# A change to a kernel

A Trainium2 kernel in raw Bass. Each change is traced through the code before it is run; then its result is given, and at the end why.

## The inputs

From the reference program:

~~~python
D_MODEL = 1024
BATCH = 1
SEQ = 512
DEPTH = 2
CHUNK = 64
N_A_LAYERS = DEPTH // 2
N_B_LAYERS = DEPTH - N_A_LAYERS
A_WIDTH = 2 * D_MODEL
A_GROUP_LEN = 128
A_HEAD_CH = 128
A_HEADS = A_WIDTH // A_HEAD_CH
B_HEAD_DIM = 64
B_HEADS = D_MODEL // B_HEAD_DIM
B_WIDTH = B_HEADS * B_HEAD_DIM
B_PREV_CHUNKS = 8
B_BAND = (B_PREV_CHUNKS + 1) * CHUNK
B_LEFT_PAD = B_PREV_CHUNKS * CHUNK
REL_CLIP = 256
N_REL = 2 * REL_CLIP + 1
EPS = 1e-6
NEG_INF = -1e30
DEPTH_2 = 1
HG_HEADS = 8
HG_DIM = 128
HG_WIDTH = HG_HEADS * HG_DIM
HG_CHUNK = 32
MLA_HEADS = 8
QK_NOPE = 128
QK_ROPE = 64
QK_DIM = QK_NOPE + QK_ROPE
V_DIM = 128
Q_LORA = 3 * D_MODEL // 8
KV_LORA = D_MODEL // 4
MLA_WIDTH = MLA_HEADS * V_DIM
Q_BLOCK = 128
ROPE_THETA = 10000.0
N_BRANCH = 2
IN_SPLITS = (HG_WIDTH, HG_WIDTH, HG_WIDTH, HG_WIDTH,
             Q_LORA, KV_LORA, QK_ROPE, MLA_WIDTH,
             N_BRANCH * D_MODEL)
IN_COLS = sum(IN_SPLITS)
_drawn_inputs = setup_inputs
def setup_inputs(seed=0):
    out = dict(first_inputs(seed))
    for name, value in second_inputs(seed + 1).items():
        if name != "x":
            out[name + "_2"] = value
    return out
def setup_inputs(seed=0):
    import zlib
    import numpy as np
    out = dict(_drawn_inputs(seed))
    spreads = {}
    factors = {'a_norm_g': 3.305,
     'a_ln_g': 8.0,
     'a_ln_b': 8.0,
     'kv_norm_g': 8.0,
     'b_norm_g': 8.0,
     'final_norm_g': 2.71,
     'norm_g_2': 5.962,
     'b_gate_2': 8.0,
     'lb_logits_2': 8.0,
     'hg_norm_g_2': 28.646,
     'q_a_g_2': 8.0,
     'kv_a_g_2': 8.0,
     'final_norm_g_2': 7.745}
    for name, (base, spread) in spreads.items():
        noise = np.random.default_rng([zlib.crc32(name.encode()), seed]).standard_normal(out[name].shape)
        drawn = base * np.exp(spread * noise) if base else spread * noise
        out[name] = __import__('jax').numpy.asarray(drawn.astype(out[name].dtype))
    for name, factor in factors.items():
        out[name] = (out[name] * factor).astype(out[name].dtype)
    return out
~~~

## The kernel

This version passes the check below. Parts that the changes do not touch are left out, as marked.

~~~python
from contextlib import ExitStack
import numpy as np
import concourse.bass as bass
from concourse import mybir
F32 = mybir.dt.float32
F32R = mybir.dt.float32r
U32 = mybir.dt.uint32
ALU = mybir.AluOpType
ACT = mybir.ActivationFunctionType
P = 128
S = 512
D = 1024
KT = D // P
TT = S // P
AW = 2048
AH = AW // P
BH, BD = 16, 64
# ... lines 18 to 25 left out
MH = 8
QL, KL = 3, 2
DN_BANK = (1, 0, 2, 5, 4)
W2B = (0, 1, 3, 2)
NOPE, ROPE = 128, 64
EPS = 1e-6
NEG = -1e30
SLAB = 1024
LOOKAHEAD = 3
def slab_order():
    order = [("v", n) for n in range(16)] + [("uz", n) for n in range(32)] + [("w1", n) for n in range(16)]
# ... lines 37 to 39 left out
    for h in range(HH):
        order += [("hq", h), ("hf", h)] + ([("mz", h - 1)] if h >= 1 else [])
        order += ([("hv", TT + n) for n in range(TT)] if h == 0 else []) + [("hz", h)]
    order += [("dn", 0), ("dn", 1), ("mz", HH - 1), ("dn", 2), ("dn", 3), ("dn", 4), ("dn", 5)]
    order += [("g0", 0), ("pa", 0)]
    for h in range(MH - 1):
        order += [("qk", h), ("g0", h + 1)] + ([("uv", h // 2)] if h % 2 == 0 else []) + [("pa", h + 1)]
    order += [("qk", MH - 1), ("g1", 0), ("g1", 1), ("g1", 2)]
    for m in range(KT):
        order += [("pb", m)] + ([("g1", m + 3)] if m + 3 < KT else [])
    return order + [("w3", n) for n in range(KT)]
ORDER = slab_order()
NSLAB = len(ORDER)
AT = {slab: n for n, slab in enumerate(ORDER)}
KEPT = [("w3", m) for m in range(KT // 2)]
RING = {slab: n for n, slab in enumerate(slab for slab in ORDER if slab not in KEPT)}
LOADS = [got for slab in RING for got in ([slab, ("w3", slab[1])] if slab in [("pb", m) for m in range(KT // 2)] else [slab])]
LD = {slab: n for n, slab in enumerate(LOADS)}
FREED = list(RING)
def slab_width(n):
    name, i = LOADS[n]
    if name == "qk":
        return (QL * (2 - i % 2) + KL) * P
    return KL * 2 * P if name == "uv" else SLAB
# ... lines 64 to 78 stand in the diff
KW = [S - P * k for k in range(TT)]
KO = [sum(KW[:k]) for k in range(TT)]
AB = (2 * S, 5 * S + 2 * P)
AK = ((0, S, 2 * S, S + KW[1]), (2 * P + S, 2 * P, 0, 2 * P + KW[1]))
AO = [(0, 2)] * (PAIRS - 1) + [(7, 2)]
AQ = [[AK[q][TT - 1 - t] for t in range(TT)] for q in range(2)]
class Steps:
    def __init__(self, sem, names, rounds=1, prime=0):
        self.sem, self.names, self.rounds, self.prime = sem, list(names), rounds, prime
        self.n, self.next = len(self.names), 0
        assert len(set(self.names)) == self.n
    def did(self, name):
        assert self.names[self.next % self.n] == name, (name, self.names[self.next % self.n])
        self.next += 1
        return self.sem
    def at(self, name, r=0):
# ... lines 95 to 101 stand in the diff
            return where.enter_context(nc.sbuf_tensor(name, shape, dt))
        def sem(name):
            return ctx.enter_context(nc.semaphore(name))
        vec = sb("vec", [P, NVEC], F32)
        cst = sb("cst", [P, 2 * P + 1], F32)
        ident, ones, eps = cst[:, 0:P], cst[:, P:2 * P], cst[:, 2 * P:2 * P + 1]
# ... lines 108 to 111 left out
        whi = sb("whi", [P, 4, SLAB], F32R)
        wlo = sb("wlo", [P, 4, SLAB], F32R)
        hhi = sb("hhi", [P, KT, S], F32R)
        hlo = sb("hlo", [P, KT, S], F32R)
        with ExitStack() as scope:
            x0 = sb("x0", [P, KT, S], F32, scope)
            mzg = sb("mzg", [P, KT, S], F32, scope)
        yhi = sb("yhi", [P, AH, S], F32R)
# ... lines 120 to 124 left out
        ylo = sb("ylo", [P, AH, S], F32R)
        rtok = sb("rtok", [P, 3, TT], F32)
        rt1 = sb("rt1", [P, 3, TT], F32)
        rt2 = sb("rt2", [P, 8, TT], F32)
        rt3 = sb("rt3", [P, 3, 2, TT], F32)
        g12 = sb("g12", [P, KT], F32)
        with ExitStack() as scope:
            x = sb("x", [P, KT, S], F32, scope)
            nsq = sb("nsq", [P, 2, S], F32, scope)
            nacc = sb("nacc", [P, S], F32, scope)
            nr = sb("nr", [P, 2, S], F32, scope)
            adiag = nr[:, 1, :]
            nfull = sb("nfull", [P, 3, S], F32, scope)
            bb = sb("bb", [P, AH, P], F32, scope)
            wt_all = sb("wt_all", [P, AH, P], F32, scope)
        with ExitStack() as scope:
# ... lines 141 to 143 left out
            diag = sb("diag", [P, 2, S], F32, scope)
# ... lines 145 to 202 left out
        with ExitStack() as scope:
            lhi = sb("lhi", [P, QL + KL, S], F32R, scope)
            llo = sb("llo", [P, QL + KL, S], F32R, scope)
            mcg = sb("mcg", [P, 2, S], F32, scope)
# ... lines 207 to 213 left out
            with ExitStack() as part:
# ... lines 215 to 220 left out
                mph = sb("mph", [P, SW], F32R, part)
                mpl = sb("mpl", [P, SW], F32R, part)
                msm = sb("msm", [P, 4, TT], F32, part)
# ... lines 224 to 230 stand in the diff
        bank = [banks[:, i * S:(i + 1) * S] for i in range(8)]
        raw_loaded = [sem("raw_loaded0"), sem("raw_loaded1")]
        hi_done = sem("hi_done")
        lo_done = sem("lo_done")
# ... lines 235 to 241 stand in the diff
        def steps(name, names, rounds=1, prime=0):
            s = Steps(sem(name), names, rounds, prime)
            all_steps.append(s)
            return s
        def numbered(name, n):
            return [f"{name}{i}" for i in range(n)]
# ... lines 248 to 256 left out
        nbP = steps("nb_pe", ["tok", "wide"])
        nbA = steps("nb_act", ["root"] + numbered("hi", 2 * KT))
        nbV = steps("nb_dve", ["mean", "inv", "diag", "full0"]
                    + [name for k in range(1, 2 * KT) for name in (f"full{k}", f"lo{k - 1}")] + [f"lo{2 * KT - 1}"])
        n2P = steps("n2_pe", ["tok", "wide"])
# ... lines 262 to 269 stand in the diff
        vaV = steps("va_dve", ["mask", "aggr", "eps", "inv", "shift"])
        uzP = steps("uz_pe", ["mix0", "mix1", "turn0", "turn1"], 8, prime=1)
        uzA = steps("uz_act", ["vhi", "whi", "u0", "u1", "mixed0", "mixed1", "z0", "z1"], 8, prime=1)
        uzV = steps("uz_dve", ["norm", "vlo", "wlo"] + [f"{n}{q}" for q in range(2)
                    for n in ("affine", "gate", "y", "yhi", "ylo")], 8, prime=1)
# ... lines 275 to 320 left out
        mtP = steps("mt_pe", ["t", "o"], MH)
        mtA = steps("mt_act", ["phi"], MH)
        mtV = steps("mt_dve", ["plo", "y", "yhi", "ylo"], MH)
        mcA = steps("mc_act", ["gate"], KT)
        mcV = steps("mc_dve", ["part"], KT)
# ... lines 326 to 341 stand in the diff
                    eng.sem_inc(s.sem, s.prime * s.n)
        def col(name, i=0):
# ... lines 344 to 346 left out
        def parts(slab):
            if slab in RING:
# ... lines 349 to 354 stand in the diff
            def table(q, head):
                rows = rel_tab[head, :, :]
                sp.dma_start(tab[:, q, 0:S - BD], rows[:, 0:S - BD]).then_inc(ld_tab[q], 16)
                sp.dma_start(tab[BD:P, q, S - BD:S], rows[BD:P, S - BD:S]).then_inc(ld_tab[q], 16)
            for n in range(NSLAB):
                width = slab_width(n)
                if n < TT:
                    sp.dma_start(x0[:, 2 * n:2 * n + 2, :], xt[:, 2 * n:2 * n + 2, :]).then_inc(ld_x[n], 16)
                for q in range(2):
                    if n == AT["av", 2]:
                        sp.wait_ge(st_rel, 16)
                        sp.wait_ge(atM.sem, atM.all())
                        table(q, q)
                    for i in range(PAIRS - 1):
                        if n == AT["az", i] + 7:
                            sp.wait_ge(asV.sem, asV.at(f"max{q}", i))
                            table(q, 2 * i + 2 + q)
                for m in range(KT):
                    if n == AT["pa", m] + 7:
                        sp.wait_ge(mcV.sem, mcV.at("part", m))
                        sp.dma_start(tk[m, :, :], mcg[:, m % 2, :]).then_inc(st_t[m % 2], 16)
                    if m < 2 and n == AT["qk", MH - 1] + 6 + m:
                        sp.wait_ge(slab_used, AT["qk", MH - 1] + 1)
                        sp.wait_ge(st_t[m % 2], 16 * (KT // 2))
                        sp.dma_start(mgt[:, m % 2, :], tk[m, :, :]).then_inc(ld_t[m % 2], 16)
                    if m >= 2 and RING.get(LOADS[n]) == RING["pb", m - 2] + 5:
                        sp.wait_ge(mgV.sem, mgV.at("sum", m - 2))
                        sp.dma_start(mgt[:, m % 2, :], tk[m, :, :]).then_inc(ld_t[m % 2], 16)
# ... lines 383 to 393 stand in the diff
                width = slab_width(n)
                pool.wait_ge(hi_done, n + 1)
                hi, lo = parts(LOADS[n])
                nc.gpsimd.tensor_tensor(lo[:, 0:width], raw[:, n % 2, 0:width], f32(hi[:, 0:width]),
                                        ALU.subtract).then_inc(lo_done, 1)
        @block.tensor
        def _(pe):
            prime(pe, [uzP])
            def mm3(dst, a, b, first, last):
                nc.tensor.matmul(dst, a[0], b[0], start=first, stop=False)
                nc.tensor.matmul(dst, a[1], b[0], start=False, stop=False)
                return nc.tensor.matmul(dst, a[0], b[1], start=False, stop=last)
            def slab(name, i, dst, rhs, first=True, last=True, between=None, tiles=None, offset=0, heads=None,
                     ks=range(KT)):
# ... lines 408 to 413 left out
                        pe.wait_ge(heads.sem, heads.at("ylo", k))
# ... lines 415 to 430 left out
            def mean_squares():
                pe.wait_ge(proV.sem, proV.at(f"acc{KT - 1}"))
                pe.wait_ge(proV.sem, proV.at("bb"))
                for t in range(TT):
                    tok = nc.tensor.matmul(bank[4][:, t:t + 1], acc0[:, t * P:(t + 1) * P], ones[:, 0:1], start=True,
# ... lines 436 to 447 left out
                        pe.wait_ge(proV.sem, proV.at("mean"))
                        pe.wait_ge(n0[2].sem, n0[2].at("mean"))
# ... lines 450 to 460 left out
            for i in range(0, 8):
# ... lines 462 to 470 left out
                pe.wait_ge(uzV.sem, uzV.at("wlo", i))
                for q in range(2):
                    pe.wait_ge(uzA.sem, uzA.at(f"mixed{q}", i - 1))
                    cols = slice(q * P, (q + 1) * P)
# ... lines 475 to 505 left out
                            pe.wait_ge(w1V.sem, w1V.at("lo", k))
# ... lines 507 to 519 left out
                            pe.wait_ge(w1V.sem, w1V.at("acc", KT - 1))
# ... lines 521 to 525 left out
                            pe.wait_ge(nbV.sem, nbV.at("diag"))
                            nc.tensor.matmul(bank[3], ones, adiag, start=True, stop=True).then_inc(nbP.did("wide"), 1)
# ... lines 528 to 575 left out
            pe.wait_ge(auV.sem, auV.at("ylo", PAIRS - 2))
# ... lines 577 to 609 left out
                        pe.wait_ge(n2V.sem, n2V.at("diag"))
                        nc.tensor.matmul(bank[3], ones, diag[:, 0, :], start=True, stop=True).then_inc(n2P.did("wide"), 1)
# ... lines 612 to 630 left out
                        pe.wait_ge(htV.sem, htV.at("diag", s - 1))
# ... lines 632 to 648 left out
                pe.wait_ge(hoA.sem, hoA.at("sq", u))
# ... lines 650 to 748 left out
                    pe.wait_ge(mcV.sem, mcV.at("part", r))
# ... lines 750 to 763 left out
            def ml_attended(s):
                pe.wait_ge(mtV.sem, mtV.at("plo", s))
                pe.wait_ge(mvV.sem, mvV.at("lo1", s // 2))
                cols = slice((s % 2) * P, (s % 2 + 1) * P)
# ... lines 768 to 771 left out
            def ml_values(p):
# ... lines 773 to 776 left out
                for t in range(TT):
                    cols = slice(t * P, (t + 1) * P)
# ... lines 779 to 783 left out
            def ml_scores(r):
                pe.wait_ge(mpV.sem, mpV.at("klo", r))
                pe.wait_ge(mrV.sem, mrV.at("lo1", r // 2))
                for t, (b, c) in enumerate([(5, QW[2]), (6, 0), (5, 0), (4, 0)]):
                    cols, keys, to = slice(t * P, (t + 1) * P), slice(0, QW[t]), bank[b][:, c:c + QW[t]]
# ... lines 789 to 794 left out
            for g, t in enumerate((0, QL)):
                for b in range(TT):
                    tok = nc.tensor.matmul(bank[6][:, g * TT + b:g * TT + b + 1], dsq[:, t, b * P:(b + 1) * P], ones[:, 0:1],
# ... lines 798 to 801 left out
            pe.wait_ge(dnV.sem, dnV.at("diag"))
            for g, b in enumerate((6, 3)):
                wide = nc.tensor.matmul(bank[b], ones, ddiag[:, g, :], start=True, stop=True)
# ... lines 805 to 808 left out
            for r in range(MH):
# ... lines 810 to 820 left out
                if r == 0:
                    pe.wait_ge(mcV.sem, mcV.at("part", 0))
                if r >= 1:
                    if r >= 2:
                        pe.wait_ge(mtV.sem, mtV.at("y", r - 2))
# ... lines 826 to 832 left out
                    slab("g1", 1, bank[2], h)
            ml_turned(MH - 1)
            pe.wait_ge(mgA.sem, mgA.at("gate", 0))
# ... lines 836 to 899 stand in the diff
            act.dma_start(cst[:, :], consts).then_inc(ld_vec, 16)
            prime(act, [uzA])
            cuts = iter(range(NSLAB))
            def cut():
                n = next(cuts, None)
                if n is None:
                    return
                width = slab_width(n)
                act.wait_ge(raw_loaded[n % 2], 16 * (n // 2 + 1))
                slab = LOADS[n]
                if slab in KEPT:
                    act.wait_ge(slab_used, AT["pa", KT - 1] + 1)
                elif RING[slab] >= 4:
                    act.wait_ge(slab_used, AT[FREED[RING[slab] - 4]] + 1)
                nc.scalar.activation(parts(slab)[0][:, 0:width], raw[:, n % 2, 0:width], ACT.Copy).then_inc(hi_done, 1)
            def used(name, i):
                act.wait_ge(slab_used, AT[name, i] + 1)
            act.wait_ge(ld_vec, 32)
            for j in range(TT):
                cut()
                act.wait_ge(ld_x[j], 16)
                for t in (2 * j, 2 * j + 1):
                    nc.scalar.activation(yhi[:, KT + t, :], x0[:, t, :], ACT.Copy,
                                         scale=col("a_g", t)).then_inc(proA.did(f"hi{t}"), 1)
# ... lines 924 to 933 left out
            act.wait_ge(proV.sem, proV.at("inv"))
            nc.scalar.activation(rtok[:, 2, :], rtok[:, 1, :], ACT.Sqrt).then_inc(proA.did("tok"), 1)
            act.wait_ge(n0[2].sem, n0[2].at("inv"))
            nc.scalar.activation(r0[:, 0, :], r0[:, 1, :], ACT.Sqrt).then_inc(n0[1].did("root"), 1)
            act.wait_ge(proA.sem, proA.at("tok"))
            for r in range(4):
# ... lines 940 to 947 left out
                for t in range(TT):
                    nc.scalar.activation(vraw[:, t, r * S:(r + 1) * S], bank[4 * (r % 2) + t], ACT.Gelu_apprx_tanh,
                                         scale=rtok[:, 2, t:t + 1]).then_inc(vA.did(f"gelu{t}"), 1)
# ... lines 951 to 956 left out
            act.wait_ge(vaV.sem, vaV.at("inv"))
# ... lines 958 to 969 left out
                act.wait_ge(uzV.sem, uzV.at("wlo", i))
# ... lines 971 to 990 left out
                    act.wait_ge(w1V.sem, w1V.at("acc", m - 2))
# ... lines 992 to 1037 left out
            act.wait_ge(nbV.sem, nbV.at("inv"))
# ... lines 1039 to 1103 left out
                    act.wait_ge(hoV.sem, hoV.at("ylo", u - 1))
# ... lines 1105 to 1217 left out
            act.wait_ge(dnV.sem, dnV.at("inv"))
# ... lines 1219 to 1229 left out
                    act.wait_ge(mgV.sem, mgV.at("lo", m - 2))
# ... lines 1231 to 1240 left out
            act.wait_ge(dnP.sem, dnP.at("wide"))
# ... lines 1242 to 1248 left out
            for r in range(MH):
# ... lines 1250 to 1259 left out
                if even:
                    act.wait_ge(mrV.sem, mrV.at("sum", p))
                    for q in range(2):
                        rows = slice(ROPE * q, ROPE * (q + 1))
# ... lines 1264 to 1270 left out
                if even:
                    used("uv", p)
                    if r >= 1:
                        act.wait_ge(mtP.sem, mtP.at("o", r - 1))
                    for b in range(2):
                        nc.scalar.activation(mv2[:, 0, 2 * b:2 * b + 2, :], bank[b].rearrange("p (t v) -> p t v", t=2),
                                             ACT.Copy).then_inc(mvA.did(f"hi{b}"), 1)
                    cut()
                act.wait_ge(msV.sem, msV.at("neg", r))
                for t in range(TT):
                    row = msc[:, QO[t]:QO[t] + QW[t]]
                    e = nc.scalar.activation(row, row, ACT.Exp, bias=msm[:, 1, t:t + 1], accum_out=msm[:, 2, t:t + 1])
                e.then_inc(msA.did("exp"), 1)
            gate1(1)
            cut()
            ml_probabilities(MH - 1)
# ... lines 1287 to 1292 stand in the diff
                if m + 2 < KT:
                    gate1(m + 2)
                cut()
# ... lines 1296 to 1317 stand in the diff
            prime(dve, [uzV])
            def used(name, i):
                dve.wait_ge(slab_used, AT[name, i] + 1)
            def add_square(v, t, name="acc"):
                if t == 0:
                    V.tensor_copy(nacc[:, :], nsq[:, 0, :]).then_inc(v.did(f"{name}0"), 1)
                else:
                    dve.wait_ge(v.sem, v.at(f"{name}{t - 1}"))
                    V.tensor_tensor(nacc[:, :], nacc[:, :], nsq[:, t % 2, :], ALU.add).then_inc(v.did(f"{name}{t}"), 1)
            def cols(name, n, first=0):
                return [vec[:, VEC[name] + first + t:VEC[name] + first + t + 1] for t in range(n)]
# ... lines 1329 to 1351 left out
            for n in range(AH):
                last = V.scalar_tensor_tensor(bb[:, n, :], bank[4 + n // 4][:, (n % 4) * P:(n % 4 + 1) * P],
                                              cols("ln_b", 1, n)[0], bb[:, n, :], ALU.mult, ALU.add)
            last.then_inc(proV.did("bb"), 1)
            dve.wait_ge(proP.sem, proP.at("tok"))
            V.tensor_scalar(rtok[:, 0, :], bank[4][:, 0:TT], 1.0 / D, EPS, ALU.mult, ALU.add).then_inc(proV.did("mean"), 1)
            dve.wait_ge(proV.sem, proV.at("mean"))
            V.reciprocal(rtok[:, 1, :], rtok[:, 0, :]).then_inc(proV.did("inv"), 1)
            dve.wait_ge(proP.sem, proP.at("ms"))
            V.tensor_scalar(r0[:, 0, :], bank[5], 1.0 / D, EPS, ALU.mult, ALU.add).then_inc(n0[2].did("mean"), 1)
            dve.wait_ge(n0[2].sem, n0[2].at("mean"))
# ... lines 1363 to 1368 left out
            V.tensor_tensor(lb[:, 2, :], lb[:, 1, :], lb[:, 0, :], ALU.mult).then_inc(proV.did("low"), 1)
            dve.wait_ge(proV.sem, proV.at("low"))
            V.tensor_scalar(lb[:, 3, :], lb[:, 2, :], -1.0, 1.0, ALU.mult, ALU.add).then_inc(proV.did("high"), 1)
# ... lines 1372 to 1376 left out
            dve.wait_ge(n0[1].sem, n0[1].at("root"))
# ... lines 1378 to 1400 left out
            dve.wait_ge(vaA.sem, vaA.at("root"))
# ... lines 1402 to 1414 left out
                dve.wait_ge(uzA.sem, uzA.at("whi", i))
                V.tensor_tensor(wtlo[:, :, :], wt[:, :, :], f32(wthi[:, :, :]), ALU.subtract).then_inc(uzV.did("wlo"), 1)
# ... lines 1417 to 1443 left out
                dve.wait_ge(w1A.sem, w1A.at("sq", m))
                if m == 0:
                    V.tensor_copy(nacc[:, :], nsq[:, 0, :]).then_inc(w1V.did("acc"), 1)
                else:
                    dve.wait_ge(w1V.sem, w1V.at("acc", m - 1))
                    V.tensor_tensor(nacc[:, :], nacc[:, :], nsq[:, m % 2, :], ALU.add).then_inc(w1V.did("acc"), 1)
                dve.wait_ge(w1A.sem, w1A.at("hi", m))
                V.scalar_tensor_tensor(hlo[:, m, :], x[:, m, :], cols("kv_g", KT)[m], f32(hhi[:, m, :]), ALU.mult,
                                       ALU.subtract).then_inc(w1V.did("lo"), 1)
            dve.wait_ge(nbP.sem, nbP.at("tok"))
            V.tensor_scalar(rt1[:, 0, :], bank[1][:, 0:TT], 1.0 / D, EPS, ALU.mult, ALU.add).then_inc(nbV.did("mean"), 1)
            dve.wait_ge(nbV.sem, nbV.at("mean"))
            V.reciprocal(rt1[:, 1, :], rt1[:, 0, :]).then_inc(nbV.did("inv"), 1)
            dve.wait_ge(nbA.sem, nbA.at("root"))
            V.tensor_tensor(adiag.rearrange("p (t n) -> p t n", n=P), ident.unsqueeze(1).to_broadcast([P, TT, P]),
                            rt1[:, 2, :].unsqueeze(2).to_broadcast([P, TT, P]), ALU.mult).then_inc(nbV.did("diag"), 1)
            dve.wait_ge(nbP.sem, nbP.at("wide"))
# ... lines 1461 to 1504 left out
                V.tensor_copy(hhi[:, i, :], ay[:, :]).then_inc(auV.did("yhi"), 1)
                dve.wait_ge(auV.sem, auV.at("yhi", i))
                V.tensor_tensor(hlo[:, i, :], ay[:, :], f32(hhi[:, i, :]), ALU.subtract).then_inc(auV.did("ylo"), 1)
# ... lines 1508 to 1546 left out
            V.tensor_tensor(g12[:, :], vec[:, VEC["fin1"]:VEC["fin1"] + KT], vec[:, VEC["n2_g"]:VEC["n2_g"] + KT],
                            ALU.mult).then_inc(w2V.did("gain"), 1)
# ... lines 1549 to 1555 left out
                    dve.wait_ge(w2A.sem, w2A.at(("sq" if name == "acc" else "sqg") + str(m)))
# ... lines 1557 to 1561 left out
            dve.wait_ge(n2P.sem, n2P.at("tok"))
            V.tensor_scalar(rt2[:, 0, :], bank[0][:, 0:TT], 1.0 / D, EPS, ALU.mult, ALU.add).then_inc(n2V.did("mean"), 1)
            dve.wait_ge(n2V.sem, n2V.at("mean"))
            V.reciprocal(rt2[:, 5, :], rt2[:, 0, :]).then_inc(n2V.did("inv"), 1)
            dve.wait_ge(n2V.sem, n2V.at("inv"))
            V.scalar_tensor_tensor(rt2[:, 1, :], bank[0][:, TT:2 * TT], 1.0 / D, rt2[:, 5, :], ALU.mult,
                                   ALU.mult).then_inc(n2V.did("part"), 1)
            dve.wait_ge(n2V.sem, n2V.at("part"))
# ... lines 1570 to 1574 left out
            dve.wait_ge(n2A.sem, n2A.at("root"))
            V.tensor_tensor(diag[:, 0, :].rearrange("p (t n) -> p t n", n=P), ident.unsqueeze(1).to_broadcast([P, TT, P]),
                            rt2[:, 6, :].unsqueeze(2).to_broadcast([P, TT, P]), ALU.mult).then_inc(n2V.did("diag"), 1)
            dve.wait_ge(n2P.sem, n2P.at("wide"))
# ... lines 1579 to 1603 left out
                dve.wait_ge(hoA.sem, hoA.at("root", u))
# ... lines 1605 to 1609 left out
                V.tensor_copy(yhi[:, u, :], ho[:, 0, :]).then_inc(hoV.did("yhi"), 1)
                dve.wait_ge(hoV.sem, hoV.at("yhi", u))
                V.tensor_tensor(ylo[:, u, :], ho[:, 0, :], f32(yhi[:, u, :]), ALU.subtract).then_inc(hoV.did("ylo"), 1)
# ... lines 1613 to 1616 left out
                dve.wait_ge(htP.sem, htP.at("diag", s))
# ... lines 1618 to 1706 left out
                V.tensor_tensor(mt1[:, 0, :], src, mm[:, 1, :], ALU.mult).then_inc(steps_.did("turn"), 1)
# ... lines 1708 to 1717 left out
            def ml_probabilities(s):
# ... lines 1719 to 1721 left out
                for b, c, n in ((4, 0, KW[0]), (5, KW[0], KW[1]), (6, KW[0] + KW[1], KW[2] + KW[3])):
                    last = V.tensor_tensor(mpl[:, c:c + n], bank[b][:, 0:n], f32(mph[:, c:c + n]), ALU.subtract)
# ... lines 1724 to 1729 left out
                V.tensor_copy(yhi[:, KT + s, :], mt1[:, 1, :]).then_inc(mtV.did("yhi"), 1)
                dve.wait_ge(mtV.sem, mtV.at("yhi", s))
# ... lines 1732 to 1741 left out
            dve.wait_ge(dnP.sem, dnP.at("tok"))
# ... lines 1743 to 1745 left out
            dve.wait_ge(dnV.sem, dnV.at("mean"))
# ... lines 1747 to 1749 left out
            dve.wait_ge(dnA.sem, dnA.at("root"))
# ... lines 1751 to 1765 left out
            for r in range(MH):
# ... lines 1767 to 1774 left out
                        dve.wait_ge(mtV.sem, mtV.at("ylo", r - 2))
# ... lines 1776 to 1780 left out
                if even:
                    for q in range(2):
                        of, to = slice(ROPE * q, ROPE * (q + 1)), slice(ROPE * (1 - q), ROPE * (2 - q))
# ... lines 1784 to 1803 left out
                V.reciprocal(msm[:, 3, :], msm[:, 2, :]).then_inc(msV.did("inv"), 1)
                dve.wait_ge(msV.sem, msV.at("inv", r))
# ... lines 1806 to 1808 left out
                last.then_inc(msV.did("p"), 1)
                if r < MH - 1:
# ... lines 1811 to 1826 stand in the diff
                used("pb", m)
                dve.wait_ge(mgA.sem, mgA.at("gate", m))
                V.tensor_tensor(mcg[:, m % 2, :], bank[m % 2], mcg[:, m % 2, :], ALU.mult).then_inc(mgV.did("b"), 1)
                dve.wait_ge(ld_t[m % 2], 16 * (m // 2 + 1))
                dve.wait_ge(mgV.sem, mgV.at("b", m))
                V.tensor_tensor(mcg[:, m % 2, :], mcg[:, m % 2, :], mgt[:, m % 2, :], ALU.add).then_inc(mgV.did("sum"), 1)
# ... lines 1833 to 1879 stand in the diff
    k, c = wm.shape
    a = wm.reshape(k // D, KT, P, c // P, P)
    return a.transpose(3, 0, 2, 1, 4).reshape(-1, P, SLAB)
# ... lines 1883 to 1888 left out
def _weights(i):
# ... lines 1890 to 1901 left out
    for h in range(MH):
        parts = [uq[h, :, :, :NOPE].reshape(P, -1)]
# ... lines 1904 to 1915 left out
def _tables():
    f = np.float32
    p, c = np.arange(P)[:, None], np.arange(S)[None, :]
    consts = np.concatenate([np.eye(P, dtype=f), np.ones((P, P), f), np.full((P, 1), EPS, f)], axis=1)
# ... lines 1920 to 1924 left out
    inv = f(10000.0) ** (-np.arange(0, ROPE, 2, dtype=f) / f(ROPE))
    ang = np.arange(S, dtype=f)[None, :] * inv[:, None]
    cos, sin = np.cos(ang), np.sin(ang)
    turn = np.concatenate([cos, cos, cos, cos])
    across = np.concatenate([sin, -sin, sin, -sin])
    return consts, np.concatenate([starts, causal, *cross], axis=1).astype(f), np.stack([later, turn, across], axis=1).astype(f)
def kernel(**inputs):
    import concourse.bacc as _bacc
    from concourse.bass_utils import run_bass_kernel_spmd as _run
    i = {name: np.asarray(a) for name, a in inputs.items()}
# ... lines 1935 to 1941 stand in the diff
        "xt": i["x"][0].T.reshape(KT, P, S).transpose(1, 0, 2),
        "w": _weights(i),
        "vecs": np.concatenate(vecs, axis=1),
# ... lines 1945 to 1950 stand in the diff
    nc = _bacc.Bacc("TRN2", target_bir_lowering=False, num_devices=1)
    args = [nc.dram_tensor(n, a.shape, F32, kind="ExternalInput").ap() for n, a in arrays.items()]
# ... lines 1953 to 1959 stand in the diff
~~~

## The check

Each version is built for the chip and then run in the instruction-level simulator with its race detector on. The run must end, and the outputs must be finite and agree with the reference within bounds. A version can fail by a data race, a semaphore race, a deadlock, NaN or inf, wrong values, a read of memory that it has not written, or a refusal by the build. The simulator fills memory that was never written with NaN and refuses most reads of bytes that still belong to an earlier tile.

## Change 1, to the kernel above

~~~diff
--- before.py
+++ after.py
@@ -64,15 +64,12 @@
 VEC, _at = {}, 0
 for _name, _cols in [("a_g", KT), ("ln_g", AH), ("ln_b", AH), ("kv_g", KT), ("b_g", KT), ("fin1", KT),
                      ("n2_g", KT), ("gate", 2 * KT), ("lb0", HH), ("lb1", HH), ("hg_g", 1), ("qa_g", QL),
-                     ("kva_g", KL), ("fin2", KT)]:
+                     ("kva_g", KL)]:
     VEC[_name] = _at
     _at += _cols
 NVEC = _at
-W3B = (2, 3, 0, 1)
-W3_ORDER = [(g, m) for g in range(2) for m in range(KT)]
-TOK_AT = 9
-OUT0 = [range(0), range(0, 2), range(2, 4), range(4, 6), range(6, 8), range(0)]
-HALF = [slice(S // 2 * g, S // 2 * (g + 1)) for g in range(2)]
+W3B = (2, 3, 4, 5, 6, 7, 0, 1)
+GROUPS = [(g, t) for g in range(2) for t in range(TT)]
 QW = [P * (q + 1) for q in range(TT)]
 QO = [sum(QW[:q]) for q in range(TT)]
 SW = sum(QW)
@@ -95,7 +92,7 @@
         return (r + self.prime) * self.n + (self.names.index(name) + 1)
     def all(self):
         return (self.rounds + self.prime) * self.n
-def build(nc, xt, w, vecs, ws, bs, relx, consts, masks_hg, masks_ml, xs, rel_tab, tk, out):
+def build(nc, xt, w, vecs, ws, bs, relx, fins, consts, masks_hg, masks_ml, xs, rel_tab, tk, out):
     ctx = ExitStack()
     with ctx:
         def sb(name, shape, dt, where=ctx):
@@ -224,7 +221,9 @@
         with ExitStack() as scope:
             sb("room_x2", [P, KT, S], F32, scope)
             mgt = sb("mgt", [P, 2, S], F32, scope)
-            sb("room_n", [P, 6, S], F32, scope)
+            fin1 = sb("fin1", [P, D], F32, scope)
+            sb("room_mcg", [P, 2, S], F32, scope)
+            fin2 = sb("fin2", [P, D], F32, scope)
             mgh = sb("mgh", [P, KT, S], F32R, scope)
             mgl = sb("mgl", [P, KT, S], F32R, scope)
         banks = ctx.enter_context(nc.psum_tensor("banks", [P, 8 * S], F32))
@@ -235,7 +234,7 @@
         slab_used = sem("slab_used")
         ld_vec, ld_ws, ld_bs, ld_wt = sem("ld_vec"), sem("ld_ws"), sem("ld_bs"), sem("ld_wt")
         ld_x = [sem(f"ld_x0_{p}") for p in range(KT // 2)]
-        ld_x1, ld_tab, ld_hm, ld_mm, ld_x3 = sem("ld_x1"), [sem("ld_tab0"), sem("ld_tab1")], sem("ld_hm"), sem("ld_mm"), sem("ld_x3")
+        ld_x1, ld_tab, ld_hm, ld_mm, ld_x3, ld_fin = sem("ld_x1"), [sem("ld_tab0"), sem("ld_tab1")], sem("ld_hm"), sem("ld_mm"), sem("ld_x3"), sem("ld_fin")
         st_x, st_rel, st_out = sem("st_x"), sem("st_rel"), sem("st_out")
         st_t, ld_t = [sem("st_t0"), sem("st_t1")], [sem("ld_t0"), sem("ld_t1")]
         all_steps = []
@@ -262,8 +261,8 @@
         n2A = steps("n2_act", ["root"] + numbered("hi", KT))
         n2V = steps("n2_dve", ["mean", "inv", "part", "eps", "inv2", "both", "diag", "full0"]
                     + [name for k in range(1, KT) for name in (f"full{k}", f"lo{k - 1}")] + [f"lo{KT - 1}"])
-        x3P = steps("x3_pe", ["wide"])
-        x3V = steps("x3_dve", ["diag"] + numbered("x", KT))
+        x3P = steps("x3_pe", ["turn0", "turn1"])
+        x3V = steps("x3_dve", numbered("x", KT))
         vA = steps("v_act", numbered("gelu", TT), 4)
         vV = steps("v_dve", numbered("stats", TT), 4)
         vaA = steps("va_act", ["root"])
@@ -326,16 +325,13 @@
         mgA = steps("mg_act", ["gate"], KT)
         mhA = steps("mh_act", ["hi"], KT)
         mgV = steps("mg_dve", ["b", "sum", "lo"], KT)
-        w3P = steps("w3_pe", numbered("m", KT) + ["tok0", "wide0", "tok1", "wide1"])
-        late = W3_ORDER[TOK_AT + 1:]
-        w3A = steps("w3_act", [f"sq{g}{m}" for g, m in W3_ORDER[:TOK_AT + 1]] + ["root0"]
-                    + [f"sq{g}{m}" for g, m in late] + ["root1"])
-        def sums(tiles):
-            return [name for g, m in tiles for name in ([f"x{g}{m}"] + ([f"acc{g}{m}"] if m < KT - 1 else []))]
-        w3V = steps("w3_dve", sums(W3_ORDER[:TOK_AT + 1]) + ["mean0", "inv0", "diag0"]
-                    + [name for j, tile in enumerate(late) for name in
-                       sums([tile]) + [f"out0{t}" for t in OUT0[j]]]
-                    + ["mean1", "inv1", "diag1"] + [f"out1{t}" for t in range(KT)])
+        w3P = steps("w3_pe", numbered("g", KT))
+        w3A = steps("w3_act", numbered("sq", TT)
+                    + [name for t in range(TT) for name in (f"sq{TT + t}", f"root{t}", f"low{t}")])
+        w3V = steps("w3_dve", ["x0"] + [name for t in range(1, TT) for name in (f"x{t}", f"gain{t - 1}")]
+                    + [f"x{TT}", f"gain{TT - 1}", "part"]
+                    + [name for t in range(TT) for name in
+                       ([f"x{TT + t}"] if t else []) + [f"mean{t}", f"inv{t}", f"high{t}"]])
         def prime(eng, those):
             for s in those:
                 if s.prime:
@@ -349,6 +345,8 @@
                 return whi[:, RING[slab] % 4, :], wlo[:, RING[slab] % 4, :]
             tiles = slice(2 * slab[1], 2 * slab[1] + 2)
             return [u[:, tiles, :].rearrange("p k n -> p (k n)") for u in (yhi, ylo)]
+        low_half = [u[:, 0:KT, :].rearrange("p (m j) n -> p m (j n)", j=2) for u in (yhi, ylo)]
+        w3_parts = (low_half, (whi, wlo))
         block = ctx.enter_context(nc.Block())
         @block.sync
         def _(sp):
@@ -383,11 +381,10 @@
                 if n >= 2:
                     sp.wait_ge(lo_done, n - 1)
                 sp.dma_start(raw[:, n % 2, 0:width], w[n, :, 0:width]).then_inc(raw_loaded[n % 2], 16)
-            for g in range(2):
-                for t in range(KT):
-                    sp.wait_ge(w3V.sem, w3V.at(f"out{g}{t}"))
-                    sp.dma_start(out[t, :, HALF[g]], x[:, t, HALF[g]]).then_inc(st_out, 16)
-            sp.wait_ge(st_out, 32 * KT)
+            for t in range(TT):
+                sp.wait_ge(w3V.sem, w3V.at(f"high{t}"))
+                sp.dma_start(out[t, :, S:D], x[:, TT + t, :]).then_inc(st_out, 16)
+            sp.wait_ge(st_out, 32 * TT)
         @block.gpsimd
         def _(pool):
             for n in range(NSLAB):
@@ -836,64 +833,47 @@
             slab("g1", 2, bank[3], h)
             pe.wait_ge(mtV.sem, mtV.at("y", MH - 2))
             ml_attended(MH - 1)
+            def residual_turned(g):
+                if g == 0:
+                    pe.wait_ge(ld_x3, 16)
+                    pe.wait_ge(mtV.sem, mtV.all())
+                else:
+                    pe.wait_ge(x3V.sem, x3V.at(f"x{TT - 1}"))
+                for t in range(TT):
+                    for k in range(TT):
+                        last = nc.tensor.transpose(bank[4 + t][:, k * P:(k + 1) * P], x[:, TT * g + k, t * P:(t + 1) * P], ident)
+                last.then_inc(x3P.did(f"turn{g}"), 1)
             pe.wait_ge(mvV.sem, mvV.all())
             for m in range(KT):
                 if m >= 2:
                     pe.wait_ge(mgV.sem, mgV.at("b", m - 2))
                 slab("pb", m, bank[m % 2], y_upper, heads=mtV if m == 0 else None)
-                if m == 1:
-                    pe.wait_ge(x3V.sem, x3V.at("diag"))
-                    nc.tensor.matmul(bank[5], ones, nfull[:, 1, :], start=True, stop=True).then_inc(x3P.did("wide"), 1)
+                if m == 2:
+                    residual_turned(0)
+                if m == 4:
+                    residual_turned(1)
                 if m + 3 < KT:
                     pe.wait_ge(mgA.sem, mgA.at("gate", m + 1))
                     slab("g1", m + 3, bank[3 - (m + 3) % 2], h)
-            def out_slab(at, ks=range(KT)):
-                g, m = W3_ORDER[at]
-                pe.wait_ge(lo_done, LD["w3", m] + 1)
-                hi, lo = parts(("w3", m))
+            def out_group(at, ks=range(KT)):
+                g, t = GROUPS[at]
+                pe.wait_ge(lo_done, LD["w3", TT * g + TT - 1] + 1)
+                rows = slice(t * P, (t + 1) * P)
                 for k in ks:
                     if at == 0:
                         pe.wait_ge(mgV.sem, mgV.at("lo", k))
-                    cols = slice(k * P, (k + 1) * P)
-                    last = mm3(bank[W3B[at % 4]][:, HALF[0]], (hi[:, cols], lo[:, cols]),
-                               (mgh[:, k, HALF[g]], mgl[:, k, HALF[g]]), k == 0, k == KT - 1)
-                if KT - 1 not in ks:
-                    return
-                if g == 0:
-                    last.then_inc(w3P.did(f"m{m}"), 1)
-                else:
-                    last.then_inc(slab_used, 1)
-            def out_tokens(g):
-                pe.wait_ge(w3V.sem, w3V.at(f"acc{g}{KT - 2}"))
-                pe.wait_ge(w3A.sem, w3A.at(f"sq{g}{KT - 1}"))
-                for b in range(2):
-                    blk = slice(S // 2 * g + P * b, S // 2 * g + P * (b + 1))
-                    to = bank[7][:, 2 * g + b:2 * g + b + 1]
-                    nc.tensor.matmul(to, nacc[:, blk], ones[:, 0:1], start=True, stop=False)
-                    tok = nc.tensor.matmul(to, nsq[:, (KT - 1) % 2, blk], ones[:, 0:1], start=False, stop=True)
-                tok.then_inc(w3P.did(f"tok{g}"), 1)
-            def out_wide(g):
-                pe.wait_ge(w3V.sem, w3V.at(f"diag{g}"))
-                nc.tensor.matmul(bank[6 - g][:, HALF[0]], ones, nr[:, 0, HALF[g]], start=True,
-                                 stop=True).then_inc(w3P.did(f"wide{g}"), 1)
+                    last = mm3(bank[W3B[at]], (mgh[:, k, rows], mgl[:, k, rows]),
+                               [u[:, :, k * P:(k + 1) * P] for u in w3_parts[g]], k == 0, k == KT - 1)
+                if KT - 1 in ks:
+                    last.then_inc(w3P.did(f"g{at}"), 1)
             pe.wait_ge(mgA.sem, mgA.all())
-            for at in range(2):
-                out_slab(at, done_keys)
-            pe.wait_ge(mgV.sem, mgV.at("b", KT - 2))
-            out_slab(2, done_keys)
-            for at in range(3):
-                out_slab(at, last_key)
-            for at in range(3, 2 * KT):
-                if at >= 4:
-                    g, m = W3_ORDER[at - 4]
-                    pe.wait_ge(w3V.sem, w3V.at(f"x{g}{m}"))
-                out_slab(at)
-                if at == TOK_AT:
-                    out_tokens(0)
-                if at == TOK_AT + 1:
-                    out_wide(0)
-            out_tokens(1)
-            out_wide(1)
+            out_group(0, done_keys)
+            out_group(1, done_keys)
+            out_group(0, last_key)
+            out_group(1, last_key)
+            pe.wait_ge(x3V.sem, x3V.all())
+            for at in range(2, KT):
+                out_group(at)
         @block.scalar
         def _(act):
             act.dma_start(vec[:, :], vecs).then_inc(ld_vec, 16)
@@ -1287,6 +1267,8 @@
             cut()
             act.wait_ge(mtP.sem, mtP.all())
             act.dma_start(x[:, :, :], xs).then_inc(ld_x3, 16)
+            act.dma_start(fin1[:, :], fins[0, :].partition_broadcast(P)).then_inc(ld_fin, 16)
+            act.dma_start(fin2[:, :], fins[1, :].partition_broadcast(P)).then_inc(ld_fin, 16)
             for m in range(KT):
                 act.wait_ge(mgV.sem, mgV.at("sum", m))
                 nc.scalar.activation(mgh[:, m, :], mcg[:, m % 2, :], ACT.Copy).then_inc(mhA.did("hi"), 1)
@@ -1296,22 +1278,21 @@
                 cut()
                 if m < len(KEPT):
                     cut()
-            def square(g, m):
-                act.wait_ge(w3V.sem, w3V.at(f"x{g}{m}"))
-                if m >= 2:
-                    act.wait_ge(w3V.sem, w3V.at(f"acc{g}{m - 2}"))
-                nc.scalar.activation(nsq[:, m % 2, HALF[g]], x[:, m, HALF[g]], ACT.Square).then_inc(w3A.did(f"sq{g}{m}"), 1)
-            def root(g):
-                act.wait_ge(w3V.sem, w3V.at(f"inv{g}"))
-                nc.scalar.activation(rt1[:, 2, 2 * g:2 * g + 2], rt1[:, 1, 2 * g:2 * g + 2],
-                                     ACT.Sqrt).then_inc(w3A.did(f"root{g}"), 1)
-            for at, (g, m) in enumerate(W3_ORDER):
-                if at < KT:
+            for at, (g, t) in enumerate(GROUPS):
+                if at < 2:
                     cut()
-                square(g, m)
-                if at == TOK_AT:
-                    root(0)
-            root(1)
+                    cut()
+                act.wait_ge(w3V.sem, w3V.at(f"x{at}"))
+                nc.scalar.activation(mgt[:, at % 2, :], x[:, at, :], ACT.Square,
+                                     accum_out=rt3[:, 0, g, t:t + 1]).then_inc(w3A.did(f"sq{at}"), 1)
+                if g == 1:
+                    act.wait_ge(w3V.sem, w3V.at(f"inv{t}"))
+                    nc.scalar.activation(rt1[:, 2, t:t + 1], rt1[:, 1, t:t + 1], ACT.Sqrt).then_inc(w3A.did(f"root{t}"), 1)
+                    act.wait_ge(w3A.sem, w3A.at(f"root{t}"))
+                    nc.scalar.activation(x[:, t, :], x[:, t, :], ACT.Copy,
+                                         scale=rt1[:, 2, t:t + 1]).then_inc(w3A.did(f"low{t}"), 1)
+                    act.wait_ge(w3A.sem, w3A.at(f"low{t}"))
+                    act.dma_start(out[t, :, 0:S], x[:, t, :]).then_inc(st_out, 16)
         @block.vector
         def _(dve):
             V = nc.vector
@@ -1811,16 +1792,16 @@
                     part0(r + 1)
             ml_probabilities(MH - 1)
             ml_output(MH - 1)
-            dve.wait_ge(mtP.sem, mtP.all())
-            V.tensor_tensor(nfull[:, 1, :].rearrange("p (t n) -> p t n", n=P), ident.unsqueeze(1).to_broadcast([P, TT, P]),
-                            rt2[:, 7, :].unsqueeze(2).to_broadcast([P, TT, P]), ALU.mult).then_inc(x3V.did("diag"), 1)
-            def normed(k):
-                V.scalar_tensor_tensor(x[:, k, :], x[:, k, :], cols("fin1", KT)[k], bank[5], ALU.mult,
-                                       ALU.mult).then_inc(x3V.did(f"x{k}"), 1)
+            def normed(at):
+                g, t = GROUPS[at]
+                V.scalar_tensor_tensor(x[:, at, :], bank[4 + t], rt2[:, 7, t:t + 1], fin1[:, S * g:S * (g + 1)], ALU.mult,
+                                       ALU.mult).then_inc(x3V.did(f"x{at}"), 1)
             for m in range(KT):
                 if m == 3:
-                    dve.wait_ge(ld_x3, 16)
-                    dve.wait_ge(x3P.sem, x3P.at("wide"))
+                    dve.wait_ge(ld_fin, 32)
+                    dve.wait_ge(x3P.sem, x3P.at("turn0"))
+                if m == 5:
+                    dve.wait_ge(x3P.sem, x3P.at("turn1"))
                 if 3 <= m < 7:
                     normed(2 * m - 6)
                     normed(2 * m - 5)
@@ -1833,47 +1814,27 @@
                 dve.wait_ge(mhA.sem, mhA.at("hi", m))
                 V.tensor_tensor(mgl[:, m, :], mcg[:, m % 2, :], f32(mgh[:, m, :]), ALU.subtract).then_inc(mgV.did("lo"), 1)
             dve.wait_ge(x3V.sem, x3V.all())
-            def residual(g, m):
-                if g == 0:
-                    dve.wait_ge(w3P.sem, w3P.at(f"m{m}"))
-                else:
-                    used("w3", m)
-                V.tensor_tensor(x[:, m, HALF[g]], x[:, m, HALF[g]], bank[W3B[W3_ORDER.index((g, m)) % 4]][:, HALF[0]],
-                                ALU.add).then_inc(w3V.did(f"x{g}{m}"), 1)
-                if m == KT - 1:
-                    return
-                dve.wait_ge(w3A.sem, w3A.at(f"sq{g}{m}"))
-                if m == 0:
-                    V.tensor_copy(nacc[:, HALF[g]], nsq[:, 0, HALF[g]]).then_inc(w3V.did(f"acc{g}0"), 1)
-                else:
-                    dve.wait_ge(w3V.sem, w3V.at(f"acc{g}{m - 1}"))
-                    V.tensor_tensor(nacc[:, HALF[g]], nacc[:, HALF[g]], nsq[:, m % 2, HALF[g]],
-                                    ALU.add).then_inc(w3V.did(f"acc{g}{m}"), 1)
-            def factors(g):
-                two = slice(2 * g, 2 * g + 2)
-                dve.wait_ge(w3P.sem, w3P.at(f"tok{g}"))
-                V.tensor_scalar(rt1[:, 0, two], bank[7][:, two], 1.0 / D, EPS, ALU.mult, ALU.add).then_inc(w3V.did(f"mean{g}"), 1)
-                dve.wait_ge(w3V.sem, w3V.at(f"mean{g}"))
-                V.reciprocal(rt1[:, 1, two], rt1[:, 0, two]).then_inc(w3V.did(f"inv{g}"), 1)
-                dve.wait_ge(w3A.sem, w3A.at(f"root{g}"))
-                V.tensor_tensor(nr[:, 0, HALF[g]].rearrange("p (t n) -> p t n", n=P), ident.unsqueeze(1).to_broadcast([P, 2, P]),
-                                rt1[:, 2, two].unsqueeze(2).to_broadcast([P, 2, P]), ALU.mult).then_inc(w3V.did(f"diag{g}"), 1)
-            def finished(g, t):
-                V.scalar_tensor_tensor(x[:, t, HALF[g]], x[:, t, HALF[g]], cols("fin2", KT)[t], bank[6 - g][:, HALF[0]],
-                                       ALU.mult, ALU.mult).then_inc(w3V.did(f"out{g}{t}"), 1)
-            for at, (g, m) in enumerate(W3_ORDER):
-                residual(g, m)
-                if at == TOK_AT:
-                    factors(0)
-                if at > TOK_AT:
-                    if at == TOK_AT + 2:
-                        dve.wait_ge(w3P.sem, w3P.at("wide0"))
-                    for t in OUT0[at - TOK_AT - 1]:
-                        finished(0, t)
-            factors(1)
-            dve.wait_ge(w3P.sem, w3P.at("wide1"))
-            for t in range(KT):
-                finished(1, t)
+            def gained(t):
+                dve.wait_ge(w3A.sem, w3A.at(f"sq{t}"))
+                V.tensor_tensor(x[:, t, :], x[:, t, :], fin2[:, 0:S], ALU.mult).then_inc(w3V.did(f"gain{t}"), 1)
+            for at, (g, t) in enumerate(GROUPS):
+                dve.wait_ge(w3P.sem, w3P.at(f"g{at}"))
+                V.tensor_tensor(x[:, at, :], x[:, at, :], bank[W3B[at]], ALU.add).then_inc(w3V.did(f"x{at}"), 1)
+                if 1 <= at <= TT:
+                    gained(at - 1)
+                if at == TT:
+                    V.tensor_scalar(rt3[:, 1, 0, :], rt3[:, 0, 0, :], 1.0 / D, EPS, ALU.mult, ALU.add).then_inc(w3V.did("part"), 1)
+                    dve.wait_ge(w3V.sem, w3V.at("part"))
+                if g == 1:
+                    one = slice(t, t + 1)
+                    dve.wait_ge(w3A.sem, w3A.at(f"sq{at}"))
+                    V.scalar_tensor_tensor(rt1[:, 0, one], rt3[:, 0, 1, one], 1.0 / D, rt3[:, 1, 0, one], ALU.mult,
+                                           ALU.add).then_inc(w3V.did(f"mean{t}"), 1)
+                    dve.wait_ge(w3V.sem, w3V.at(f"mean{t}"))
+                    V.reciprocal(rt1[:, 1, one], rt1[:, 0, one]).then_inc(w3V.did(f"inv{t}"), 1)
+                    dve.wait_ge(w3A.sem, w3A.at(f"root{t}"))
+                    V.scalar_tensor_tensor(x[:, at, :], x[:, at, :], rt1[:, 2, one], fin2[:, S:D], ALU.mult,
+                                           ALU.mult).then_inc(w3V.did(f"high{t}"), 1)
         for s in all_steps:
             assert s.next % s.n == 0 and s.next, s.names
 def _feature_slabs(wm):
@@ -1935,7 +1896,7 @@
     vecs = [i[n].reshape(-1, P).T for n in ("a_norm_g", "a_ln_g", "a_ln_b", "kv_norm_g", "b_norm_g",
                                             "final_norm_g", "norm_g_2", "b_gate_2")]
     vecs += [i["lb_logits_2"][0].reshape(-1, P).T, i["lb_logits_2"][1].reshape(-1, P).T]
-    vecs += [i[n].reshape(-1, P).T for n in ("hg_norm_g_2", "q_a_g_2", "kv_a_g_2", "final_norm_g_2")]
+    vecs += [i[n].reshape(-1, P).T for n in ("hg_norm_g_2", "q_a_g_2", "kv_a_g_2")]
     rel = i["b_rel_bias"][0][:, ::-1]
     consts, masks_hg, masks_ml = _tables()
     arrays = {
@@ -1945,6 +1906,7 @@
         "ws": np.pad(i["a_w_s"][0].transpose(2, 0, 1), ((0, 0), (0, 2), (0, 0))),
         "bs": i["a_b_s"][0],
         "relx": np.pad(rel, ((0, 0), (255, 0)), mode="edge")[:, :RELX],
+        "fins": np.stack([i["final_norm_g"], i["final_norm_g_2"]]),
         "consts": consts, "masks_hg": masks_hg, "masks_ml": masks_ml,
     }
     arrays = {n: np.ascontiguousarray(a) for n, a in arrays.items()}
@@ -1953,7 +1915,7 @@
     args.append(nc.dram_tensor("x_kept", (P, KT, S), F32, kind="Internal").ap())
     args.append(nc.dram_tensor("rel_tab", (BH, P, S), F32, kind="Internal").ap())
     args.append(nc.dram_tensor("parts_kept", (KT, P, S), F32, kind="Internal").ap())
-    args.append(nc.dram_tensor("out", (KT, P, S), F32, kind="ExternalOutput").ap())
+    args.append(nc.dram_tensor("out", (TT, P, D), F32, kind="ExternalOutput").ap())
     build(nc, *args)
     r = _run(nc, [arrays], core_ids=[0])
-    return np.asarray(r.results[0]["out"]).reshape(D, S).T.reshape(1, S, D)
+    return np.asarray(r.results[0]["out"]).reshape(1, S, D)
~~~

### Trace

1. The diff, in order.
   - Tables: `fin2` leaves `VEC`. `W3B` becomes eight banks. `GROUPS` is (0,0)..(1,3).
   - `build` gains the `fins` argument.
   - The last SBUF scope: `room_n` [P,6,S] becomes `fin1` [P,D], `room_mcg` [P,2,S], `fin2` [P,D].
   - New semaphore `ld_fin`.
   - Step lists `x3P`, `x3V`, `w3P`, `w3A`, `w3V` are rewritten.
   - `w3_parts` views `yhi/ylo` and `whi/wlo`.
   - Sync: stores `x[:, 4+t]` to `out[t, :, S:D]`.
   - PE: `residual_turned` on banks 4-7; `out_group` replaces `out_slab`, `out_tokens`, `out_wide`.
   - ACT: two `fins` loads, squares with `accum_out` into `rt3`, roots, low-half scaling and stores.
   - DVE: `normed` from PSUM, `gained`, new factors.
   - Host: `vecs`, `fins`, and `out` as (TT, P, D).

2. Step lists. `w3A` is sq0..sq3, then sq4, root0, low0, and so on. The ACT loop issues sq0..sq3, then per t sq(4+t), root t, low t, so it agrees. `w3V` is x0, x1, gain0, x2, gain1, x3, gain2, x4, gain3, part, mean0, inv0, high0, x5, and so on. The DVE loop at 0 gives x0, at 1 gives x1, gain0, at 4 gives x4, gain3, part, mean0, inv0, high0. They agree. `x3V` names x0..x7; `normed(2m-6)`, `normed(2m-5)` for m=3..6 give 0..7.

3. Residual turn cycle. Can PE and DVE wait on each other? PE after pb 2 runs `residual_turned(0)`, which waits `ld_x3` and `mtV.all()`, both earlier than the pb loop on DVE. DVE m=3 waits turn0, then writes x0, x1; m=4 writes x2, x3 after finishing m=3, which needs pb 3 and is issued before `residual_turned(1)`. PE after pb 4 waits x3. DVE m=4 then uses pb 4, already issued. DVE m=5 waits turn1. No cycle.

4. Banks 4-7 in the turn. The second turn overwrites banks that `normed(0..3)` reads; `pe.wait_ge(x3V.sem, x3V.at(f"x{TT - 1}"))` orders that. `normed(t)` overwrites `x[:, t]` after turn0 completes, and turn 1 reads only `x[:, 4..7]`. Closed by the `turn0` wait.

5. Output banks. Groups 0 and 1 use banks 2 and 3, freed by `mgA.all()`. Groups 2-5 use 4-7, freed by `x3V.all()`. Groups 6 and 7 use banks 0 and 1, last read by `mgV` b6 and b7; `out_group(0, last_key)` presumably contains k=7 and so waits `lo` 7, later than both on DVE. The definition of `last_key` is left out.

6. Weight slots. Group 1 assumes slab w3 4+j sits in ring slot j. `RING[slab] % 4` gives that only if the ring length is a multiple of four. Part of `slab_order` is left out, so this stays open.

7. Placement of the new SBUF tensors. Which live bytes do `fin1` and `fin2` cover? `sb` takes `where.enter_context(nc.sbuf_tensor(...))`, so each closed scope returns its bytes, and the overlay of `x` with later buffers depends on that. Taking S floats as the unit (2 KiB):
   - Final scope: `room_x2` 0-8, `mgt` 8-10, `fin1` 10-12 (D = 2S), `room_mcg` 12-14, `fin2` 14-16, `mgh` 16-24.
   - Multi-head scope: `lhi` is [P, QL + KL, S] with QL=3, KL=2, so 0-5; `llo` 5-10; `mcg` [P,2,S] 10-12.

   The three lines `lhi`, `llo`, `mcg` are consecutive, numbers 204 to 206, and the `with` of the final scope at 224 directly follows `msm` at 223. Both `with` lines stand at the same indentation.

8. Could the two scopes have different bases? A persistent allocation before line 203 shifts both alike. The left-out lines 207 to 213 could only shift the final base upward if they allocated in `ctx`; the name `room_mcg` would need `mcg` at 12-14, that is, the final base two units lower than the multi-head base. No printed line does that, and nothing stands between 223 and 224 that could release such bytes. So `fin1` occupies exactly `mcg`, and `room_mcg` protects the two units after it.

9. Is `mcg` live when `fin1` lands? The load is issued by `act.dma_start(fin1[:, :], fins[0, :].partition_broadcast(P)).then_inc(ld_fin, 16)`, after `act.wait_ge(mtP.sem, mtP.all())`. By then PE has passed `mgA.at("gate", 0)`, so gate 0 already stands in `mcg[:, 0]`, and `gate1(1)` has been issued for the other half. The DVE consumers come later:
   - m=0: `V.tensor_tensor(mcg[:, m % 2, :], bank[m % 2], mcg[:, m % 2, :], ALU.mult)` after `used("pb", 0)`, then the `sum` write.
   - ACT m=0: reads `mcg[:, 0]` into `mgh`, then `gate1(2)` follows.
   - DVE m=0: reads `mcg[:, 0]` for `mgl`.

   The only wait on the load is `dve.wait_ge(ld_fin, 32)` at m == 3. For m = 0, 1, 2 nothing orders the DMA write of these bytes with DVE reads and writes.

10. Does program order on ACT help? The DMA page of the Trainium skill says the ordering available is the completion semaphore; the transfer runs on the SDMA engines after issue, and ACT goes on. ACT's own reads of `mcg` for `mgh` do not wait on `ld_fin` either. The conflict is therefore a write by DMA against unordered reads and writes by DVE and ACT.

11. Consequence in values. A landing before b0 replaces gate 0 by the `final_norm_g` vector in every partition. A landing after m=0 and before `normed(0)` is in turn overwritten by gate 2 or the b products, so `fin1` is not the gain at m=3 either. From m=3 on, `gate` and `sum` keep writing `mcg` while `normed` reads `fin1[:, S*g:S*(g+1)]`, so values are wrong as well. The race comes first, since its two accesses are unordered on every schedule.

12. `fin2` at 14-16 overlays part of the left-out multi-head buffers, and the load waits only on PE's `mtP`; whether DVE or ACT still uses those bytes cannot be read here.

13. Final stage itself. `rt3[:, 0, 0, :]` gets sq0..sq3 and `gained(3)` waits sq3 before `part`. `low{t}` scales `x[:, t]` on ACT after `inv{t}`, which DVE signals after `gain3`. `mgt[:, at % 2]` holds squares nobody reads; two ACT writes two groups apart are chained through `x{at}`. ACT's store waits `low{t}`, sync's waits `high{t}`, and 8 stores give 128 = 32*TT.

14. Weighing. The step lists, cycles and banks traced come out sound; ring slots and the bytes under `fin2` rest on unseen lines. The fault found is `fin1` laid over `mcg`, with a DMA into it that no wait orders against the gate, `b`, `sum` and `hi` accesses. Wrong values would follow, but the race detector meets the overlap first. Forecast: a data race.

Verdict before the run: it fails with a data race (chance of passing: 16 in 100).

### Result

The version failed with a data race.

~~~text
RaceCondition: Single-core race (core 0)
READ(mcg) without proper synchronization with prior op WRITE(fin1) that updates ld_fin to 16, but this READ only waited on ld_fin >= 0. The prior op is SDMA packets on HWDGE queue of Activation (qActDynamicHW) engines 0,1,2,3,4,5,6,7,8,9,10,11,12,13,14,15 (#28 on engine 0).
Prior Instruction I-9774 : ACT DMACopy out=[dt.float32@fin1_set:[[1024, 128], [1, 1024]]] in=[dt.float32@fins_set:[[0, 128], [1, 1024]]] queue=qActDynamicHW mode=Copy oob_is_err=True cce_op=AluOpType.bypass single_packet=False ant_dge_precooked=True  update:S[ld_fin]+=16
Current Instruction I-11931 : DVE TensorTensor wait:S[mg_act]>=1 out=[dt.float32@mcg_set:[[1024, 128], [1, 512]]] in=[dt.float32@banks_set:[[4096, 128], [1, 512]], dt.float32@mcg_set:[[1024, 128], [1, 512]]] op=AluOpType.mult  update:S[mg_dve]++1
~~~

## Trying a fix

Step 9: WRITE(fin1) is its ACT load, whose update raises ld_fin by 16; READ(mcg) is the DVE gate product, waiting on mg_act >= 1 and ld_fin >= 0. Step 12 names the same slip under fin2. The gains need bytes beside mcg and loads after mtV's last use.

~~~diff
--- before.py
+++ after.py
@@ -222,6 +222,6 @@
             sb("room_x2", [P, KT, S], F32, scope)
             mgt = sb("mgt", [P, 2, S], F32, scope)
+            sb("room_mcg", [P, 2, S], F32, scope)
             fin1 = sb("fin1", [P, D], F32, scope)
-            sb("room_mcg", [P, 2, S], F32, scope)
             fin2 = sb("fin2", [P, D], F32, scope)
             mgh = sb("mgh", [P, KT, S], F32R, scope)
@@ -1268,4 +1268,5 @@
             act.wait_ge(mtP.sem, mtP.all())
             act.dma_start(x[:, :, :], xs).then_inc(ld_x3, 16)
+            act.wait_ge(mtV.sem, mtV.all())
             act.dma_start(fin1[:, :], fins[0, :].partition_broadcast(P)).then_inc(ld_fin, 16)
             act.dma_start(fin2[:, :], fins[1, :].partition_broadcast(P)).then_inc(ld_fin, 16)
~~~

Swapped, `room_mcg` lies on `mcg` at units 10-12 and `fin1` takes 12-14; the total stays. The added wait covers DVE's last attention output. It cannot close a cycle: `pb` 0 already needs `mtV`'s final `ylo`, before the `sum` on which ACT waits next. A live buffer under 12-16, the ring slots of step 6 and the number of `cut()` calls rest on unseen lines. A pass is likelier than not. Chance of passing: 71 in 100.

The patched version gave wrong values.

~~~text
output 0 (1, 512, 1024): relative error 9.985e-01 (under 2e-2 is asked for); farthest at (0, 4, 533): -29.03595733642578 for 20.943395614624023
~~~

### A second try, on top of the first

The run shows the first race gone; a fault that it hid now shows. The message gives relative error 9.985e-01 and a farthest column, 533, in the high half. Near-unrelated values in half the columns give about 1. Step 6 left the cause open: `w3_parts` reads `whi` and `wlo` in slot order. The printed parts of `slab_order` put 150 ring slabs before `w3` 4, and 150 % 4 is 2. Unless the left-out lines add 2 modulo 4, that slab misses slot 0; an added multiple of four, which is likely, leaves it in slot 2. Then the bank's blocks hold tiles 6, 7, 4, 5 while `x`, `fin2` and `out` expect 4 to 7. The repair can rotate those columns; the DVE add can do it, leaving PE's accumulation whole.

~~~diff
--- before.py
+++ after.py
@@ -1821,5 +1821,9 @@
             for at, (g, t) in enumerate(GROUPS):
                 dve.wait_ge(w3P.sem, w3P.at(f"g{at}"))
-                V.tensor_tensor(x[:, at, :], x[:, at, :], bank[W3B[at]], ALU.add).then_inc(w3V.did(f"x{at}"), 1)
+                turned = g * (RING["w3", TT] % TT) * P
+                for to, of in ((slice(0, S - turned), slice(turned, S)), (slice(S - turned, S), slice(0, turned))):
+                    if of.start < of.stop:
+                        last = V.tensor_tensor(x[:, at, to], x[:, at, to], bank[W3B[at]][:, of], ALU.add)
+                last.then_inc(w3V.did(f"x{at}"), 1)
                 if 1 <= at <= TT:
                     gained(at - 1)
~~~

The rotation comes from `RING` itself, so any starting slot gives tiles 4 to 7 in order. The two adds touch disjoint columns on one in-order engine, and only the last raises the step, so the list and its count stay. Group 0 is unrotated. If the unseen lines already align slab 4 to slot 0, nothing changes and the wrong values stay; the half-column size of the error argues against that. Chance of passing: 84 in 100.

The patched version passed the check.

The passing run confirms both cures: `fin1` off `mcg`, and the rotated add. It does not show the wait on `mtV.all()` to be needed, so "loads after mtV's last use" is unproven. Step 12 does not name "the same slip"; it leaves `fin2` open. The second try guessed at left-out slabs, and its count of 150 takes `HH`, whose line is left out, as the reference's `HG_HEADS` of 8; its patch computes the slot from `RING`. Each high-half add is now split; not run on a chip.

## Why change 1 failed

The deciding rule, from the Trainium skill's DMA page, is that for a DMA issued from SP or ACT only a waited completion semaphore orders its writes against accesses that follow its issue. Before the change these bytes lay in `room_n`, and the last stage loaded nothing into them. A chip would be harmed: the load can replace gate values, and later `mcg` writes overwrite the gain.

The second fault's rule: a view across all ring slots yields tiles in slot order. Formerly `parts(("w3", m))` looked up each slab's own slot.

The trace in hindsight. Steps 7 to 9 decided it.

Step 3 is false in "both earlier than the pb loop on DVE": only `mtV` counts DVE steps; `ld_x3` is raised by the DMA that ACT issues with `act.dma_start(x[:, :, :], xs)`.

Step 6 left open what was a second fault: with only the first patch the version gave wrong values, and rotating group 1's columns by the starting slot made it pass. `w3` 4 therefore does not start in slot 0. The exact slot rests on left-out lines.

Step 11 is too broad in "is in turn overwritten": a load that lands after gate 4 is written and before `normed(0)` still gives `normed(0)` to `normed(3)` their gain, since they read `mcg[:, 0]`, which is next written by b4 after `normed(3)`. The writes of `mcg[:, 1]` from m = 3 on spoil what `normed(4)` to `normed(7)` read.

Step 12's doubt: `fin2` stays at 14-16, and the patched version, whose loads also wait for `mtV.all()`, passed in the simulator.

Step 14 calls the step lists, cycles and banks sound, and these hold; its "The fault found" was one of two.

To carry over. When a placeholder in an overlaid SBUF scope is split to admit a new DMA destination, add up offsets in both scopes. Check that every access to another buffer on those bytes is ordered before the DMA's issue, or after both its completion and the last read of the loaded data. When slabs are read as one tile by slot number, check each slab's slot modulo the ring size.
